# A change to a kernel

A Trainium2 kernel in raw Bass. Each change is traced through the code before it is run; then its result is given, and at the end why.

## The inputs

From the reference program:

~~~python
D_MODEL = 1024
BATCH = 1
SEQ = 256
DEPTH = 2
CHUNK = 64
Q_BLOCK = 128
HEAD_DIM = 64
ROPE_THETA = 10000.0
EPS = 1e-6
A_HEADS = 4
A_VDIM = 2 * HEAD_DIM
B_HEADS = 8
C_CHANNELS = 512
CONV_WIDTH = 31
D_HEADS = 8
LEFT_CHUNKS = 8
BAND_CHUNKS = LEFT_CHUNKS + 1
BAND = BAND_CHUNKS * CHUNK
MAX_REL = 128
D_FF = 2816
N_EXPERTS = 8
TOP_K = 2
D_FF_EXPERT = 3584
N_PAIR = DEPTH // 2
A_QK = A_HEADS * 2 * HEAD_DIM
A_V = A_HEADS * A_VDIM
B_W = B_HEADS * HEAD_DIM
D_W = D_HEADS * HEAD_DIM
EVEN_SPLITS = (A_QK, A_QK, A_V, B_W, B_W, B_W)
ODD_SPLITS = (C_CHANNELS, C_CHANNELS, D_W, D_W, D_W)
EVEN_IN = sum(EVEN_SPLITS)
ODD_IN = sum(ODD_SPLITS)
EVEN_MIX = A_V + B_W
ODD_MIX = C_CHANNELS + D_W
kernel_name = 'hybrid_streaming_diff_stickbreak_conformer_moe'
_drawn_inputs = setup_inputs
def setup_inputs(seed: int = 0) -> dict:
    key = jax.random.key(seed)
    ks = iter(jax.random.split(key, 32))
    nrm = lambda shape, scale: jax.random.normal(next(ks), shape, jnp.float32) * scale
    gain = lambda shape: 1.0 + nrm(shape, 0.02)
    P = N_PAIR
    return {
        'x': nrm((BATCH, SEQ, D_MODEL), 1.0),
        'ev_norm_mix': gain((P, D_MODEL)),
        'ev_w_in': nrm((P, D_MODEL, EVEN_IN), D_MODEL ** -0.5),
        'ev_lambda_q1': nrm((P, HEAD_DIM), 0.1),
        'ev_lambda_k1': nrm((P, HEAD_DIM), 0.1),
        'ev_lambda_q2': nrm((P, HEAD_DIM), 0.1),
        'ev_lambda_k2': nrm((P, HEAD_DIM), 0.1),
        'ev_subln': gain((P, A_VDIM)),
        'ev_w_out': nrm((P, EVEN_MIX, D_MODEL), EVEN_MIX ** -0.5),
        'ev_norm_ffn': gain((P, D_MODEL)),
        'ev_ffn_gate': nrm((P, D_MODEL, D_FF), D_MODEL ** -0.5),
        'ev_ffn_up': nrm((P, D_MODEL, D_FF), D_MODEL ** -0.5),
        'ev_ffn_down': nrm((P, D_FF, D_MODEL), D_FF ** -0.5),
        'od_norm_mix': gain((P, D_MODEL)),
        'od_w_in': nrm((P, D_MODEL, ODD_IN), D_MODEL ** -0.5),
        'od_conv_w': nrm((P, CONV_WIDTH, C_CHANNELS), CONV_WIDTH ** -0.5),
        'od_conv_b': nrm((P, C_CHANNELS), 0.02),
        'od_conv_ln_g': gain((P, C_CHANNELS)),
        'od_conv_ln_b': nrm((P, C_CHANNELS), 0.02),
        'od_rel_bias': nrm((P, D_HEADS, 2 * MAX_REL + 1), 0.2),
        'od_w_out': nrm((P, ODD_MIX, D_MODEL), ODD_MIX ** -0.5),
        'od_norm_ffn': gain((P, D_MODEL)),
        'od_router': nrm((P, D_MODEL, N_EXPERTS), D_MODEL ** -0.5),
        'od_exp_gate': nrm((P, N_EXPERTS, D_MODEL, D_FF_EXPERT), D_MODEL ** -0.5),
        'od_exp_up': nrm((P, N_EXPERTS, D_MODEL, D_FF_EXPERT), D_MODEL ** -0.5),
        'od_exp_down': nrm((P, N_EXPERTS, D_FF_EXPERT, D_MODEL), D_FF_EXPERT ** -0.5),
        'final_norm': gain((D_MODEL,)),
    }
def setup_inputs(seed=0):
    import zlib
    import numpy as np
    out = dict(_drawn_inputs(seed))
    spreads = {}
    factors = {'ev_lambda_q2': 200.0,
     'od_conv_ln_g': 27.496,
     'od_conv_ln_b': 28.6,
     'final_norm': 21.896,
     'ev_subln': 3.483,
     'ev_norm_ffn': 2.814,
     'od_rel_bias': 16.579,
     'od_norm_mix': 6.865,
     'od_conv_b': 4.141,
     'od_norm_ffn': 8.0}
    for name, (base, spread) in spreads.items():
        noise = np.random.default_rng([zlib.crc32(name.encode()), seed]).standard_normal(out[name].shape)
        drawn = base * np.exp(spread * noise) if base else spread * noise
        out[name] = jnp.asarray(drawn.astype(out[name].dtype))
    for name, factor in factors.items():
        out[name] = (out[name] * factor).astype(out[name].dtype)
    return out
~~~

## The kernel

This version passes the check below. Parts that the changes do not touch are left out, as marked.

~~~python
from contextlib import ExitStack
import numpy as np
import concourse.bass as bass
from concourse import mybir
ALU = mybir.AluOpType
ACT = mybir.ActivationFunctionType
AX = mybir.AxisListType.X
F32 = mybir.dt.float32
F32R = mybir.dt.float32r
I32 = mybir.dt.int32
U32 = mybir.dt.uint32
P = 128
SEQ = 256
T = SEQ // P
D = 1024
KD = D // P
C = 512
# ... lines 18 to 21 left out
D_FF = 2816
E_FF = 3584
N_EXP = 8
# ... lines 25 to 32 left out
RAW = 6
RING = 3
HALF = 2048
FFC = D_FF // C
EC = E_FF // C
# ... lines 38 to 41 left out
G_OIN = G_DOWN + D_FF // 256
G_OOUT = G_OIN + 10
# ... lines 44 to 70 stand in the diff
    ang = ang.reshape(T, P, half).transpose(1, 0, 2).reshape(P, T * half)
    c[:, K_COS:K_COS + T * half] = np.cos(ang)
# ... lines 73 to 80 stand in the diff
        def sb(name, shape, dt=F32, at=ctx):
            return at.enter_context(nc.sbuf_tensor(name, shape, dt))
        def sem(name):
            return ctx.enter_context(nc.semaphore(name))
        raw = sb("raw", [P, RAW, HALF])
# ... lines 86 to 99 stand in the diff
            e_lo = sb("e_lo", [P, KD, SEQ], F32R, even)
            with ExitStack() as tmp:
# ... lines 102 to 135 left out
        with ExitStack() as odd:
# ... lines 137 to 158 left out
            o_r = sb("o_r", [P, T, HEADS], F32, odd)
            bn6 = sb("bn6", [P, T, 6], F32, odd)
# ... lines 161 to 208 stand in the diff
        hi_done = sem("hi_done")
        lo_done = sem("lo_done")
        pe_half = sem("pe_half")
        S = {n: sem(n) for n in (
# ... lines 213 to 215 left out
            "lam_sum lam_exp b_z b_ln b_sp b_cum b_w b_pv b_ev mx_tr mx_hi mx_lo op_add "
# ... lines 217 to 223 stand in the diff
        n_ss = [sem(f"n_ss{i}") for i in range(NORMS + 1)]
        n_std = [sem(f"n_std{i}") for i in range(NORMS + 1)]
        n_xn = [sem(f"n_xn{i}") for i in range(NORMS)]
        n_tr = [sem(f"n_tr{i}") for i in range(NORMS)]
# ... lines 228 to 261 left out
        EG = w["od_exp_gate"][0].rearrange("e (k p) n -> p e k n", p=P)
        EU = w["od_exp_up"][0].rearrange("e (k p) n -> p e k n", p=P)
        ED = w["od_exp_down"][0].rearrange("e (b p) n -> p e b n", p=P)
        def expert_src(e, u):
            one = bass.ds(e, 1)
            if u < 4 * EC:
                m, c0, k0 = (EG, EU)[u // 2 % 2], u // 4 * C, u % 2 * 4
                return m[:, one, k0:k0 + 4, c0:c0 + C].rearrange("p e k n -> p (e k) n"), 4
            b0 = 2 * (u - 4 * EC)
            return ED[:, one, b0:b0 + 2, :].rearrange("p e b n -> p (e b) n"), 2
        def gm(j, u):
            return j * JOB + (G_MOE + u)
        block = ctx.enter_context(nc.Block())
        @block.sync
        def _(sp_):
            def load_half(g, s, src, k):
                if not isinstance(g, int) or g >= RAW:
                    sp_.wait_ge(lo_done, g - (RAW - 1))
                    if not isinstance(g, int):
# ... lines 281 to 287 stand in the diff
            for g in range(RAW):
                load_half(g, g % RAW, *static_src(g))
            for i, name in enumerate(("ev_lambda_q1", "ev_lambda_k1", "ev_lambda_q2", "ev_lambda_k2")):
                sp_.dma_start(lam_in[:, i, :], w[name].broadcast_to([P, HD])).then_inc(S["lam_ld"], 16)
            sp_.dma_start(subln[:], w["ev_subln"].broadcast_to([P, P])).then_inc(S["sub_in"], 16)
            for g in range(RAW, G_OIN + RAW):
                load_half(g, g % RAW, *static_src(g))
            sp_.wait_ge(S["f_add"], 4)
            for r0, rn, name in ((0, TAPS, "od_conv_w"), (TAPS, 1, "od_conv_b"),
                                 (TAPS + 1, 1, "od_conv_ln_g"), (TAPS + 2, 1, "od_conv_ln_b")):
                src = w[name][0] if rn > 1 else w[name]
                sp_.dma_start(conv_row[r0:r0 + rn, :], src).then_inc(S["crow_in"], 16)
            sp_.dma_start(rel_in[:], w["od_rel_bias"][0]).then_inc(S["rel_ld"], 16)
            sp_.wait_ge(S["rel_rv"], 2)
            sp_.dma_start(rel_dram.ap(), rel_rev[:]).then_inc(S["rel_st"], 16)
            sp_.wait_ge(S["rel_st"], 16)
            hankel = bass.AP(rel_dram, 0, [[1, P], [3 * P, HEADS], [1, SEQ]])
            sp_.dma_start(bias[:], hankel).then_inc(S["bias_in"], 16)
            for g in range(G_OIN + RAW, G_MOE):
                load_half(g, g % RAW, *static_src(g))
            for u in range(RAW):
                load_half(G_MOE + u, (G_MOE + u) % RAW, *expert_src(0, u))
# ... lines 310 to 329 stand in the diff
            def link(ins):
                chain[0] += 1
                ins.then_inc(S["act_chain"], 1)
                act.wait_ge(S["act_chain"], chain[0])
            def hi(g, s, landed):
                act.wait_ge(raw_in[s], landed)
                if not isinstance(g, int) or g >= RING:
                    act.wait_ge(pe_half, g - (RING - 1))
                r = (s % RING)
                act.copy(whi[:, r, :], raw[:, s, :]).then_inc(hi_done, 1)
# ... lines 340 to 451 left out
            for t in range(T):
# ... lines 453 to 455 left out
                for s in range(HEADS):
                    src = ps[:, 0 if t == 0 else 2:, :].rearrange("p b c -> p (b c)")[:, s * n_k:(s + 1) * n_k]
# ... lines 458 to 470 left out
            act.copy(o_hi[:, 0:4, :], cv[:]).then_inc(S["c_hi"], 1)
# ... lines 472 to 475 left out
            for g in range(G_OOUT, G_MOE):
# ... lines 477 to 528 stand in the diff
            chain = [0]
            def link(ins):
                chain[0] += 1
                ins.then_inc(S["dve_chain"], 1)
                dve.wait_ge(S["dve_chain"], chain[0])
            def lo(g, s):
                dve.wait_ge(hi_done, g + 1)
                r = s % RING
                dve.tensor_tensor(wlo[:, r, :], raw[:, s, :], whi[:, r, :].bitcast(F32),
                                  ALU.subtract).then_inc(lo_done, 1)
            def lo_static(g):
                lo(g, g % RAW)
            def norm_rstd(n, junk):
                for t in range(T):
                    dve.tensor_tensor_reduce(out=junk[:, t, :], in0=x[:, t, :], in1=x[:, t, :], scale=1.0,
                                             scalar=0.0, op0=ALU.mult, op1=ALU.add,
                                             accum_out=ss[:, n, t:t + 1]).then_inc(n_ss[n], 1)
                dve.wait_ge(n_std[n], 1)
                link(dve.reciprocal(rstd[:, n, :], std[:, n, :]))
# ... lines 548 to 760 left out
            dve.tensor_tensor(o_lo[:, 0:4, :], cv[:], o_hi[:, 0:4, :].bitcast(F32), ALU.subtract).then_inc(S["c_lo"], 1)
            for t in range(T):
                dve.wait_ge(S["od_hi"], t + 1)
                tt = slice(t * P, (t + 1) * P)
                dve.tensor_tensor(o_lo[:, 4:8, tt], ps[:, 4 + t, :].rearrange("p (k s) -> p k s", k=4),
                                  o_hi[:, 4:8, tt].bitcast(F32), ALU.subtract).then_inc(S["od_lo"], 1)
            for g in range(G_OOUT, G_MOE):
                lo_static(g + RING)
                q = g - G_OOUT
                if q % 2:
                    n = q // 2
                    dve.wait_ge(pe_half, g + 1)
                    residual(n, (2 * n, 2 * n + 1), S["oo_add"])
# ... lines 774 to 786 stand in the diff
            link(dve.tensor_copy(logit[:], ps[:, 0:T, 0:N_EXP]))
# ... lines 788 to 790 left out
            for t in range(T):
                last = dve.max_index(topi[:, t, :], top[:, t, :], logit[:, t, :])
# ... lines 793 to 799 stand in the diff
            link(last)
            dve.tensor_tensor(sel[:], hot[:, :, 0, :], hot[:, :, 1, :], ALU.add).then_inc(S["sel_s"], 1)
            dve.wait_ge(S["g_exp"], 2)
# ... lines 803 to 809 stand in the diff
            for t in range(T):
                last = dve.scalar_tensor_tensor(out=comb[:, t, 0:N_EXP], in0=hot[:, t, 1, :], scalar=gate[:, t, 2:3],
# ... lines 812 to 814 left out
            dve.wait_ge(S["cnt_mm"], 1)
            for t in range(T):
                last = dve.scalar_tensor_tensor(out=slot[:, t, 0:N_EXP], in0=ps[:, 2 + t, 0:N_EXP], scalar=1.0,
# ... lines 818 to 892 stand in the diff
            def mm3(dst, a_hi, a_lo, b_hi, b_lo, start, stop):
                pe.matmul(dst, a_hi, b_hi, start=start, stop=False)
                pe.matmul(dst, a_hi, b_lo, start=False, stop=False)
                return pe.matmul(dst, a_lo, b_hi, start=False, stop=stop)
            def half_cols(g, r, a_hi, a_lo, k0, kn, banks, wd, start, stop, rows):
                pe.wait_ge(lo_done, g + 1)
                bh, bl = cols_view(whi[:, r, :], kn), cols_view(wlo[:, r, :], kn)
                for t, rs in enumerate(rows):
                    for k in range(kn):
                        last = mm3(ps[:, banks[t], 0:wd], a_hi[:, k0 + k, rs], a_lo[:, k0 + k, rs],
                                   bh[:, k, :], bl[:, k, :], start and k == 0, stop and k == kn - 1)
                last.then_inc(pe_half, 1)
            def half_rows(g, r, a_hi, a_lo, b0, banks, first, final, rows):
                pe.wait_ge(lo_done, g + 1)
                bh, bl = cols_view(whi[:, r, :], 2), cols_view(wlo[:, r, :], 2)
                for t, rs in enumerate(rows):
                    for k in range(2):
                        for h in range(2):
                            hs = slice(h * C, (h + 1) * C)
                            last = mm3(ps[:, banks[t][h], :], a_hi[:, b0 + k, rs], a_lo[:, b0 + k, rs],
                                       bh[:, k, hs], bl[:, k, hs], first and k == 0, final and k == 1)
                last.then_inc(pe_half, 1)
            BOTH = [slice(0, P), slice(P, SEQ)]
            def turn4(dst_bank, src_of, done, n=4):
                for i in range(n):
                    last = pe.transpose(ps[:, dst_bank, i * P:(i + 1) * P], src_of(i), ident)
                last.then_inc(done, 1)
            def norm_turn(n):
                for b in range(2 * T):
# ... lines 922 to 928 stand in the diff
            pe.wait_ge(n_lo[0], 2 * T)
# ... lines 930 to 938 left out
            for i in range(8):
# ... lines 940 to 942 left out
                c0 = (0, C, 3 * C, 4 * C)[part]
# ... lines 944 to 946 left out
            def scores(t, kT, extra, done):
                n_k = P * (t + 1)
                per = C // n_k
                for b in range(HEADS // per):
                    bank = (0 if t == 0 else 2) + b
# ... lines 952 to 1105 left out
            for b2 in range(2):
                for b in range(2):
                    for t in range(T):
                        blk = 2 * b2 + b
# ... lines 1110 to 1123 left out
            pe.wait_ge(S["r_lo_s"], 1)
# ... lines 1125 to 1129 left out
            last.then_inc(S["r_mm"], 1)
            pe.wait_ge(S["sel_s"], 1)
            lexc = cst[:, K_LEXC:K_LEXC + P]
            pe.matmul(ps[:, 2, 0:N_EXP], lexc, sel[:, 0, :], start=True, stop=True)
            pe.matmul(ps[:, 3, 0:N_EXP], ones, sel[:, 0, :], start=True, stop=False)
# ... lines 1135 to 1193 stand in the diff
        'od_w_out', 'od_norm_ffn', 'od_router', 'od_exp_gate', 'od_exp_up', 'od_exp_down', 'final_norm']
# ... lines 1195 to 1209 left out
~~~

## The check

Each version is built for the chip and then run in the instruction-level simulator with its race detector on. The run must end, and the outputs must be finite and agree with the reference within bounds. A version can fail by a data race, a semaphore race, a deadlock, NaN or inf, wrong values, a read of memory that it has not written, or a refusal by the build. The simulator fills memory that was never written with NaN and refuses most reads of bytes that still belong to an earlier tile.

## Change 1, to the kernel above

~~~diff
--- before.py
+++ after.py
@@ -44,27 +44,26 @@
 G_MOE = G_OOUT + 4
 JOB = 6 * EC
 assert JOB % RAW == 0 and JOB % RING == 0 and G_MOE % RING == 0
-OVERFLOW = 3
-JOBS = N_EXP + OVERFLOW
-K_IDENT, K_NTRI, K_DMASK, K_LEXC, K_ONES, K_IOTA, K_NONES = (P * i for i in range(7))
-K_IOTA8 = P * 7
-K_COS = K_IOTA8 + 8
+LEAD = 2
+K_IDENT, K_IOTA, K_IOTA8 = 0, P, 3 * P
+K_KEPT = K_IOTA8 + 8
+K_NTRI, K_DMASK, K_LEXC, K_ONES, K_NONES, K_FLIP, K_ROW = (P * i for i in range(7))
+K_COL = K_ROW + P
+K_COS = K_COL + SEQ
 K_SIN = K_COS + T * 32
-K_ROW = K_SIN + T * 32
-K_COL = K_ROW + P
-K_FLIP = K_COL + SEQ
-K_ALL = K_FLIP + P
+K_ALL = K_SIN + T * 32
 def constants():
-    c = np.zeros((P, K_ALL), np.float32)
+    kept, c = np.zeros((P, K_KEPT), np.float32), np.zeros((P, K_ALL), np.float32)
     p, i = np.arange(P)[:, None], np.arange(P)[None, :]
-    c[:, K_IDENT:K_IDENT + P] = p == i
+    kept[:, K_IDENT:K_IDENT + P] = p == i
+    kept[:, K_IOTA:K_IOTA + SEQ] = np.arange(SEQ)
+    kept[:, K_IOTA8:K_IOTA8 + 8] = np.arange(8)
     c[:, K_NTRI:K_NTRI + P] = np.where(p >= i, -1.0, 0.0)
     c[:, K_DMASK:K_DMASK + P] = np.where(p >= i, NEG, 0.0)
     c[:, K_LEXC:K_LEXC + P] = p < i
     c[:, K_ONES:K_ONES + P] = 1.0
-    c[:, K_IOTA:K_IOTA + P] = i
     c[:, K_NONES:K_NONES + P] = -1.0
-    c[:, K_IOTA8:K_IOTA8 + 8] = np.arange(8)
+    c[:, K_FLIP:K_FLIP + P] = p + i == P - 1
     half = HD // 2
     freq = (np.float32(10000.0) ** (-np.arange(half, dtype=np.float32) * np.float32(2.0) / np.float32(HD)))
     ang = np.arange(SEQ, dtype=np.float32)[:, None] * freq.astype(np.float32)[None, :]
@@ -73,8 +72,7 @@
     c[:, K_SIN:K_SIN + T * half] = np.sin(ang)
     c[:, K_ROW:K_ROW + P] = i < CHUNK
     c[:, K_COL:K_COL + SEQ] = np.where(np.arange(SEQ) >= SEQ - CHUNK, NEG, 0.0)
-    c[:, K_FLIP:K_FLIP + P] = p + i == P - 1
-    return c
+    return np.concatenate([kept, c], axis=1)
 def trunk(nc, w, out):
     ctx = ExitStack()
     with ctx:
@@ -86,14 +84,16 @@
         whi = sb("whi", [P, RING, HALF], F32R)
         wlo = sb("wlo", [P, RING, HALF], F32R)
         x = sb("x", [P, T, D])
-        cst = sb("cst", [P, K_ALL])
+        kept = sb("kept", [P, K_KEPT])
         gains_row = sb("gains_row", [4 * KD, P])
         gains = sb("gains", [P, 4, KD])
         ss = sb("ss", [P, 5, T])
         std = sb("std", [P, 5, T])
         rstd = sb("rstd", [P, 5, T])
         eps = sb("eps", [P, 1])
-        ident = cst[:, K_IDENT:K_IDENT + P]
+        ident = kept[:, K_IDENT:K_IDENT + P]
+        layers = ExitStack()
+        cst = sb("cst", [P, K_ALL], F32, layers)
         ones = cst[:, K_ONES:K_ONES + P]
         with ExitStack() as even:
             e_hi = sb("e_hi", [P, KD, SEQ], F32R, even)
@@ -161,48 +161,43 @@
             bn2 = sb("bn2", [P, T, 2], F32, odd)
             bsd = sb("bsd", [P, T], F32, odd)
             brs = sb("brs", [P, T], F32, odd)
+        layers.close()
         with ExitStack() as moe:
             with ExitStack() as tmp:
+                sb("cst_still", [P, K_ALL], F32, tmp)
                 m_hi = sb("m_hi", [P, KD, SEQ], F32R, tmp)
                 m_lo = sb("m_lo", [P, KD, SEQ], F32R, tmp)
+                m_full = sb("m_full", [P, 2 * T, C], F32, tmp)
+                m_xn = sb("m_xn", [P, T, D], F32, tmp)
+                gain_row = sb("gain_row", [P, D], F32, tmp)
+                router = sb("router", [P, KD, N_EXP], F32, tmp)
+                r_hi = sb("r_hi", [P, KD, N_EXP], F32R, tmp)
+                r_lo = sb("r_lo", [P, KD, N_EXP], F32R, tmp)
+                logit = sb("logit", [P, T, N_EXP], F32, tmp)
+                top = sb("top", [P, T, 8], F32, tmp)
+                topi = sb("topi", [P, T, 8], U32, tmp)
+                topf = sb("topf", [P, T, 8], F32, tmp)
+                gate = sb("gate", [P, T, 4], F32, tmp)
+                hot = sb("hot", [P, T, 2, N_EXP], F32, tmp)
+                sel = sb("sel", [P, T, N_EXP], F32, tmp)
             with ExitStack() as tmp:
-                ea_hi = sb("ea_hi", [P, E_FF // P, P], F32R, tmp)
-                ea_lo = sb("ea_lo", [P, E_FF // P, P], F32R, tmp)
-            sb("moe_tmp", [P, 2 * E_FF], F32, moe)
+                ea_hi = sb("ea_hi", [P, E_FF // P, SEQ], F32R, tmp)
+                ea_lo = sb("ea_lo", [P, E_FF // P, SEQ], F32R, tmp)
             with ExitStack() as tmp:
-                m_full = sb("m_full", [P, 2 * T, C], F32, tmp)
-            with ExitStack() as tmp:
-                y_hi = sb("y_hi", [P, D], F32R, tmp)
-                y_lo = sb("y_lo", [P, D], F32R, tmp)
-            sb("moe_tmp2", [P, 2 * D], F32, moe)
-            m_xn = sb("m_xn", [P, T, D], F32, moe)
-            h_hi = sb("h_hi", [P, T, D], F32R, moe)
-            h_lo = sb("h_lo", [P, T, D], F32R, moe)
-            g_hi = sb("g_hi", [P, KD, P], F32R, moe)
-            g_lo = sb("g_lo", [P, KD, P], F32R, moe)
-            e_s = sb("e_s", [P, C], F32, moe)
-            e_a = sb("e_a", [P, C], F32, moe)
-            gain_row = sb("gain_row", [P, D], F32, moe)
-            router = sb("router", [P, KD, N_EXP], F32, moe)
-            r_hi = sb("r_hi", [P, KD, N_EXP], F32R, moe)
-            r_lo = sb("r_lo", [P, KD, N_EXP], F32R, moe)
-            pick = sb("pick", [P, T, P], F32, moe)
-            pick_r = sb("pick_r", [P, T, P], F32R, moe)
-            put_r = sb("put_r", [P, T, P], F32R, moe)
-            logit = sb("logit", [P, T, N_EXP], F32, moe)
-            top = sb("top", [P, T, 8], F32, moe)
-            topi = sb("topi", [P, T, 8], U32, moe)
-            topf = sb("topf", [P, T, 8], F32, moe)
-            gate = sb("gate", [P, T, 4], F32, moe)
-            hot = sb("hot", [P, T, 2, N_EXP], F32, moe)
-            sel = sb("sel", [P, T, N_EXP], F32, moe)
-            comb = sb("comb", [P, T, JOBS + 1], F32, moe)
-            slot = sb("slot", [P, T, JOBS + 1], F32, moe)
-            over = sb("over", [P, 4, N_EXP], F32, moe)
-            over_w = sb("over_w", [P, OVERFLOW, N_EXP], F32, moe)
-            over_t = sb("over_t", [P, OVERFLOW, 6, N_EXP], F32, moe)
-            jobs_f = sb("jobs_f", [P, 16], F32, moe)
-            jobs_i = sb("jobs_i", [P, 16], I32, moe)
+                fin_x = sb("fin_x", [P, T, D], F32, tmp)
+            sb("moe_tmp", [P, 4 * E_FF], F32, moe)
+            y_hi = sb("y_hi", [P, D], F32R, moe)
+            y_lo = sb("y_lo", [P, D], F32R, moe)
+            h_all = sb("h_all", [P, T, D], F32, moe)
+            g_hi = sb("g_hi", [P, KD, SEQ], F32R, moe)
+            g_lo = sb("g_lo", [P, KD, SEQ], F32R, moe)
+            e_a = sb("e_a", [P, 2, C], F32, moe)
+            pick = sb("pick", [P, T, SEQ], F32, moe)
+            put_r = sb("put_r", [P, 2, T, P], F32R, moe)
+            comb = sb("comb", [P, T, N_EXP], F32, moe)
+            slot = sb("slot", [P, T, N_EXP + 1], F32, moe)
+            over_f = sb("over_f", [P, 16], F32, moe)
+            over_i = sb("over_i", [P, 16], I32, moe)
         ps = ctx.enter_context(nc.psum_tensor("ps", [P, 8, C], F32))
         rel_dram = nc.dram_tensor("rel_scratch", (HEADS, 3 * P), F32, kind="Internal")
         raw_in = [sem(f"raw_in{s}") for s in range(RAW)]
@@ -217,7 +212,7 @@
             "f_silu f_gfree f_ufree f_tr f_hi f_lo f_add "
             "oi_ev u_mul u_tr u_ev cw_tr cw_ev conv_step conv_done ct_tr ct_bn ct_sd cn_done cb_tr c_act c_hi c_lo "
             "rel_rv ot_tr ot_ev o_sc o_mx o_ex o_tr o_tev o_pv o_norm od_tr od_hi od_lo oo_add uz "
-            "h_full h_hi_s h_lo_s r_hi_s r_lo_s r_mm cnt_mm sel_s route g_exp pk pk_r ga_mm ga_hi ga_lo pt_mm pt_ev "
+            "h_full r_hi_s r_lo_s r_mm cnt_mm sel_s route g_exp pk ga_mm ga_hi ga_lo pt_mm pt_ev "
             "e_silu e_ufree e_tr e_hi e_lo y_hi_s y_lo_s sc_mm sc_add fin_n load_turn dve_chain act_chain final_ok "
         ).split()}
         NORMS = 4
@@ -281,7 +276,8 @@
                         sp_.sem_inc(S["load_turn"], 1)
                 sp_.dma_start(cols_view(raw[:, s, :], k), src).then_inc(raw_in[s], 16)
             sp_.dma_start(x[:], w["x"][0].rearrange("(t p) d -> p t d", p=P)).then_inc(S["x_in"], 16)
-            sp_.dma_start(cst[:], w["cst"]).then_inc(S["cst_in"], 16)
+            sp_.dma_start(kept[:], w["cst"][:, 0:K_KEPT]).then_inc(S["cst_in"], 16)
+            sp_.dma_start(cst[:], w["cst"][:, K_KEPT:K_KEPT + K_ALL]).then_inc(S["cst_in"], 16)
             for i, name in enumerate(("ev_norm_mix", "ev_norm_ffn", "od_norm_mix", "od_norm_ffn")):
                 sp_.dma_start(gains_row[i * KD:(i + 1) * KD, :],
                               w[name][0].rearrange("(k p) -> k p", p=P)).then_inc(S["row_in"], 16)
@@ -310,20 +306,34 @@
             sp_.wait_ge(S["oo_add"], 4)
             sp_.dma_start(gain_row[:], w["od_norm_ffn"].broadcast_to([P, D])).then_inc(S["grow_in"], 16)
             sp_.dma_start(router[:], w["od_router"][0].rearrange("(k p) e -> p k e", p=P)).then_inc(S["router_in"], 16)
-            sp_.wait_ge(S["h_full"], 2)
-            sp_.dma_start(gain_row[:], w["final_norm"].rearrange("(a d) -> a d", a=1).broadcast_to([P, D])).then_inc(S["fin_in"], 16)
-            sp_.wait_ge(S["route"], 1)
-            njobs = sp_.value_load(jobs_i[0:1, JOBS + 1:JOBS + 2], min_val=N_EXP, max_val=JOBS)
-            with sp_.Fori(0, njobs) as j:
-                e = sp_.value_load(jobs_i[0:1, bass.ds(j, 1)], min_val=0, max_val=N_EXP - 1)
-                for u in range(RAW, JOB):
-                    load_half(gm(j, u), (G_MOE + u) % RAW, *expert_src(e, u))
-                e2 = sp_.value_load(jobs_i[0:1, bass.ds(j + 1, 1)], min_val=0, max_val=N_EXP - 1)
-                for u in range(RAW):
-                    load_half(gm(j, JOB + u), (G_MOE + u) % RAW, *expert_src(e2, u))
+            def load_rest(j, e, u0, u1):
+                for u in range(u0, u1):
+                    load_half(gm(j, u), (G_MOE + u) % RAW, *expert_src(e, u % JOB))
+            with sp_.Fori(0, N_EXP - 1) as j:
+                load_rest(j, j, RAW, JOB)
+                load_rest(j, j + 1, JOB, JOB + RAW)
+            load_rest(N_EXP - 1, N_EXP - 1, RAW, JOB)
+            load_rest(N_EXP - 1, 0, JOB, JOB + RAW - 1)
+            sp_.wait_ge(S["ga_mm"], 4 * (N_EXP + 1))
+            sp_.dma_start(h_all[:, 0, :], w["final_norm"].rearrange("(a d) -> a d", a=1).broadcast_to([P, D])).then_inc(S["fin_in"], 16)
+            for s in range(RAW):
+                n_loads = (G_MOE + N_EXP * JOB + RAW - 2 - s) // RAW + 1
+                sp_.wait_ge(raw_in[s], 16 * n_loads)
             sp_.wait_ge(S["final_ok"], 2)
-            sp_.dma_start(out[0].rearrange("(t p) d -> p t d", p=P), m_xn[:]).then_inc(S["out_st"], 16)
+            sp_.dma_start(out[0].rearrange("(t p) d -> p t d", p=P), fin_x[:]).then_inc(S["out_st"], 16)
             sp_.wait_ge(S["out_st"], 16)
+        def place(n, r):
+            return ((2, 6)[r % 2], 0) if n == 2 else ((4, 6)[r // 2], r % 2 * (C // 2))
+        TILE_OF = lambda n, r: r // 2 if n == 2 else 0
+        COL_OF = lambda n, r: r % 2 * C if n == 2 else r * (C // 2)
+        WIDE = lambda n: n * (C // 2)
+        def by_tiles(eng, many, body):
+            with eng.If(many > 0):
+                body(2)
+            with eng.Else():
+                body(1)
+        def many_of(eng, e):
+            return eng.value_load(over_i[0:1, bass.ds(e, 1)], min_val=0, max_val=1)
         @block.scalar
         def _(act):
             chain = [0]
@@ -477,52 +487,57 @@
                 hi_static(g + RING)
             norm_std(3)
             norm_hi(3)
-            for t in range(T):
-                act.wait_ge(S["h_full"], t + 1)
-                act.copy(h_hi[:, t, :], m_xn[:, t, :]).then_inc(S["h_hi_s"], 1)
             act.wait_ge(S["router_in"], 16)
             act.copy(r_hi[:], router[:]).then_inc(S["r_hi_s"], 1)
             act.wait_ge(S["g_exp"], 1)
             act.activation(gate[:, :, 1], gate[:, :, 0], ACT.Exp).then_inc(S["g_exp"], 1)
-            def pick_round(i):
-                act.wait_ge(S["pk"], i + 1)
-                act.copy(pick_r[:], pick[:]).then_inc(S["pk_r"], 1)
-            def gather_hi(i):
-                for h in range(2):
-                    act.wait_ge(S["ga_mm"], 2 * i + (h + 1))
-                    act.copy(g_hi[:, 4 * h:4 * h + 4, :],
-                             ps[:, 7 - 2 * h, :].rearrange("p (k s) -> p k s", k=4)).then_inc(S["ga_hi"], 1)
-            pick_round(0)
-            gather_hi(0)
+            def gather_hi(i, n):
+                for r in range(4):
+                    act.wait_ge(S["ga_mm"], 4 * i + (r + 1))
+                    c0 = 0 if n == 2 else r // 2 * SEQ
+                    act.copy(g_hi[:, 2 * r:2 * r + 2, 0:n * P],
+                             ps[:, 2 + r % 2, c0:c0 + 2 * n * P].rearrange("p (k s) -> p k s", k=2)).then_inc(S["ga_hi"], 1)
+            def step(j, u, n):
+                hi(gm(j, u + RING), (G_MOE + u + RING) % RAW, 16 * (JOB // RAW) * j + 16 * ((G_MOE + u + RING) // RAW + 1))
+                if u == 3:
+                    act.wait_ge(S["pt_mm"], j + 1)
+                    act.copy(put_r[:], ps[:, 6, :].rearrange("p (n t s) -> p n t s", n=2, t=T)).then_inc(S["pt_ev"], 1)
+                c = u // 4 if u < 4 * EC else EC
+                if u % 4 == 1 and c <= EC and u <= 4 * EC + 1:
+                    if c or not isinstance(j, int):
+                        act.wait_ge(S["e_tr"], EC * j + c)
+                    if c < EC:
+                        act.wait_ge(pe_half, gm(j, u + 1))
+                        for t in range(n):
+                            last = act.activation(e_a[:, t, :], ps[:, t, :], ACT.Silu)
+                        last.then_inc(S["e_silu"], 1)
+                    if c:
+                        b0 = 0 if c == EC else 4
+                        for t in range(n):
+                            last = act.copy(ea_hi[:, 4 * c - 4:4 * c, t * P:(t + 1) * P],
+                                            ps[:, b0 + t, :].rearrange("p (k s) -> p k s", k=4))
+                        last.then_inc(S["e_hi"], 1)
+            def steps(j, us, n):
+                for u in us:
+                    step(j, u, n)
+            def outputs_hi(j, n):
+                for r in range(4):
+                    t, c0, wd = TILE_OF(n, r), COL_OF(n, r), WIDE(n)
+                    act.wait_ge(pe_half, gm(j, JOB))
+                    if n == 2 and r >= 2:
+                        act.wait_ge(S["sc_mm"], 8 * j + 2 * (r - 1))
+                    act.copy(y_hi[:, c0:c0 + wd], ps[:, (6, 4)[t] + c0 // C, c0 % C:c0 % C + wd]).then_inc(S["y_hi_s"], 1)
             act.wait_ge(S["route"], 1)
-            njobs = act.value_load(jobs_i[0:1, JOBS + 1:JOBS + 2], min_val=N_EXP, max_val=JOBS)
-            with act.Fori(0, njobs) as j:
-                def e_hi_evac(c):
-                    act.wait_ge(S["e_tr"], EC * j + (c + 1))
-                    act.copy(ea_hi[:, 4 * c:4 * c + 4, :],
-                             ps[:, 2, :].rearrange("p (k s) -> p k s", k=4)).then_inc(S["e_hi"], 1)
-                for u in range(JOB):
-                    g = gm(j, u + RING)
-                    hi(g, (G_MOE + u + RING) % RAW, 16 * (JOB // RAW) * j + 16 * ((G_MOE + u + RING) // RAW + 1))
-                    if u == 2:
-                        act.wait_ge(S["pt_mm"], j + 1)
-                        act.copy(put_r[:], ps[:, 7, 0:SEQ].rearrange("p (t s) -> p t s", t=T)).then_inc(S["pt_ev"], 1)
-                    if u < 4 * EC and u % 4 == 1:
-                        c = u // 4
-                        act.wait_ge(pe_half, gm(j, u + 1))
-                        if c:
-                            act.wait_ge(S["e_ufree"], EC * j + c)
-                        act.activation(e_s[:], ps[:, 0, :], ACT.Silu).then_inc(S["e_silu"], 1)
-                        if c:
-                            e_hi_evac(c - 1)
-                    if u == 4 * EC + 1:
-                        e_hi_evac(EC - 1)
-                    if u == 4 * EC + 2:
-                        pick_round(j + 1)
-                    if u == 4 * EC + 5:
-                        gather_hi(j + 1)
-                act.wait_ge(pe_half, gm(j, JOB))
-                act.copy(y_hi[:], ps[:, 3:5, :].rearrange("p b c -> p (b c)")).then_inc(S["y_hi_s"], 1)
+            many = many_of(act, 0)
+            by_tiles(act, many, lambda n: gather_hi(0, n))
+            by_tiles(act, many, lambda n: steps(0, range(LEAD), n))
+            with act.Fori(0, N_EXP) as j:
+                many, many2 = many_of(act, j), many_of(act, j + 1)
+                by_tiles(act, many, lambda n: steps(j, range(LEAD, 4 * EC), n))
+                by_tiles(act, many2, lambda n: gather_hi(j + 1, n))
+                by_tiles(act, many, lambda n: steps(j, range(4 * EC, JOB), n))
+                by_tiles(act, many, lambda n: outputs_hi(j, n))
+                by_tiles(act, many2, lambda n: steps(j + 1, range(LEAD), n))
             norm_std(4)
         @block.vector
         def _(dve):
@@ -774,13 +789,8 @@
             dve.wait_ge(S["oo_add"], 4)
             norm(3)
             dve.wait_ge(S["grow_in"], 16)
-            dve.wait_ge(n_tr[3], 2 * T)
-            for t in range(T):
-                dve.tensor_tensor(m_xn[:, t, :], m_xn[:, t, :], gain_row[:], ALU.mult).then_inc(S["h_full"], 1)
-            for t in range(T):
-                dve.wait_ge(S["h_hi_s"], t + 1)
-                dve.tensor_tensor(h_lo[:, t, :], m_xn[:, t, :], h_hi[:, t, :].bitcast(F32),
-                                  ALU.subtract).then_inc(S["h_lo_s"], 1)
+            for t in range(T):
+                dve.tensor_tensor(h_all[:, t, :], m_xn[:, t, :], gain_row[:], ALU.mult).then_inc(S["h_full"], 1)
             dve.wait_ge(S["r_hi_s"], 1)
             dve.tensor_tensor(r_lo[:], router[:], r_hi[:].bitcast(F32), ALU.subtract).then_inc(S["r_lo_s"], 1)
             dve.wait_ge(S["r_mm"], 1)
@@ -793,7 +803,7 @@
             link(last)
             link(dve.tensor_copy(topf[:], topi[:]))
             dve.tensor_tensor(gate[:, :, 0], top[:, :, 1], top[:, :, 0], ALU.subtract).then_inc(S["g_exp"], 1)
-            iota8 = cst[:, K_IOTA8:K_IOTA8 + 8]
+            iota8 = kept[:, K_IOTA8:K_IOTA8 + 8]
             for t in range(T):
                 for c in range(2):
                     last = dve.tensor_scalar(hot[:, t, c, :], iota8, topf[:, t, c:c + 1], None, ALU.is_equal)
@@ -803,7 +813,6 @@
             link(dve.tensor_scalar(gate[:, :, 2], gate[:, :, 1], 1.0, None, ALU.add))
             link(dve.reciprocal(gate[:, :, 3], gate[:, :, 2]))
             link(dve.tensor_tensor(gate[:, :, 2], gate[:, :, 1], gate[:, :, 3], ALU.mult))
-            link(dve.memset(comb[:], 0.0))
             for t in range(T):
                 last = dve.tensor_scalar(comb[:, t, 0:N_EXP], hot[:, t, 0, :], gate[:, t, 3:4], None, ALU.mult)
             link(last)
@@ -818,75 +827,84 @@
                                                 in1=sel[:, t, :], op0=ALU.add, op1=ALU.mult)
             link(last)
             link(dve.tensor_scalar(slot[:, :, 0:N_EXP], slot[:, :, 0:N_EXP], -1.0, None, ALU.add))
-            link(dve.tensor_scalar(over[:, 0, :], ps[:, 4, 0:N_EXP], float(P), None, ALU.is_gt))
-            link(dve.memset(over[:, 2, :], 0.0))
-            link(dve.tensor_tensor_scan(over[:, 1, :], over[:, 0, :], over[:, 2, :], 0.0, ALU.add, ALU.add))
-            link(dve.tensor_tensor(over[:, 3, :], over[:, 1, :], over[:, 0, :], ALU.mult))
-            link(dve.memset(jobs_f[:], 0.0))
-            link(dve.tensor_copy(jobs_f[:, 0:N_EXP], iota8))
-            link(dve.tensor_scalar(jobs_f[:, JOBS + 1:JOBS + 2], over[:, 1, N_EXP - 1:N_EXP], float(N_EXP), None, ALU.add))
-            for k in range(OVERFLOW):
-                link(dve.tensor_scalar(over_w[:, k, :], over[:, 3, :], float(k + 1), None, ALU.is_equal))
-                for i in range(5):
-                    src = (iota8, comb[:, 0, 0:N_EXP], comb[:, 1, 0:N_EXP], slot[:, 0, 0:N_EXP], slot[:, 1, 0:N_EXP])[i]
-                    last = dve.tensor_tensor(over_t[:, k, i, :], src, over_w[:, k, :], ALU.mult)
-                link(last)
-                dve.tensor_reduce(jobs_f[:, N_EXP + k:N_EXP + k + 1], over_t[:, k, 0, :], AX, ALU.add)
-                dve.tensor_reduce(comb[:, :, N_EXP + k], over_t[:, k, 1:3, :], AX, ALU.add)
-                link(dve.tensor_reduce(slot[:, :, N_EXP + k], over_t[:, k, 3:5, :], AX, ALU.add))
-            link(dve.tensor_scalar(slot[:, :, N_EXP:JOBS], slot[:, :, N_EXP:JOBS], -float(P), None, ALU.add))
+            link(dve.memset(over_f[:], 0.0))
+            link(dve.tensor_scalar(over_f[:, 0:N_EXP], ps[:, 4, 0:N_EXP], float(P), None, ALU.is_gt))
+            link(dve.tensor_copy(over_i[:], over_f[:]))
             def make_pick(i):
                 for t in range(T):
-                    last = dve.tensor_scalar(pick[:, t, :], cst[:, K_IOTA:K_IOTA + P], slot[:, t, bass.ds(i, 1)],
+                    last = dve.tensor_scalar(pick[:, t, :], kept[:, K_IOTA:K_IOTA + SEQ], slot[:, t, bass.ds(i, 1)],
                                              None, ALU.is_equal)
                 last.then_inc(S["pk"], 1)
-            def gather_lo(i):
-                for h in range(2):
-                    dve.wait_ge(S["ga_hi"], 2 * i + (h + 1))
-                    dve.tensor_tensor(g_lo[:, 4 * h:4 * h + 4, :], ps[:, 7 - 2 * h, :].rearrange("p (k s) -> p k s", k=4),
-                                      g_hi[:, 4 * h:4 * h + 4, :].bitcast(F32), ALU.subtract).then_inc(S["ga_lo"], 1)
-            dve.tensor_copy(jobs_i[:], jobs_f[:]).then_inc(S["route"], 1)
+            def gather_lo(i, n):
+                for r in range(4):
+                    dve.wait_ge(S["ga_hi"], 4 * i + (r + 1))
+                    c0 = 0 if n == 2 else r // 2 * SEQ
+                    rs = slice(2 * r, 2 * r + 2)
+                    dve.tensor_tensor(g_lo[:, rs, 0:n * P], ps[:, 2 + r % 2, c0:c0 + 2 * n * P].rearrange("p (k s) -> p k s", k=2),
+                                      g_hi[:, rs, 0:n * P].bitcast(F32), ALU.subtract).then_inc(S["ga_lo"], 1)
+            def step(j, u, n):
+                lo(gm(j, u + RING), (G_MOE + u + RING) % RAW)
+                c = u // 4 if u < 4 * EC else EC
+                if u % 4 == 1 and c and u <= 4 * EC + 1:
+                    dve.wait_ge(S["e_hi"], EC * j + c)
+                    b0 = 0 if c == EC else 4
+                    for t in range(n):
+                        blk, tt = slice(4 * c - 4, 4 * c), slice(t * P, (t + 1) * P)
+                        last = dve.tensor_tensor(ea_lo[:, blk, tt], ps[:, b0 + t, :].rearrange("p (k s) -> p k s", k=4),
+                                                 ea_hi[:, blk, tt].bitcast(F32), ALU.subtract)
+                    last.then_inc(S["e_lo"], 1)
+                if u < 4 * EC and u % 4 == 3:
+                    dve.wait_ge(pe_half, gm(j, u + 1))
+                    dve.wait_ge(S["e_silu"], EC * j + (c + 1))
+                    for t in range(n):
+                        last = dve.tensor_tensor(e_a[:, t, :], ps[:, 2 + t, :], e_a[:, t, :], ALU.mult)
+                    last.then_inc(S["e_ufree"], 1)
+                if u == 8:
+                    dve.wait_ge(S["pt_mm"], j + 1)
+                    make_pick(j + 1)
+            def steps(j, us, n):
+                for u in us:
+                    step(j, u, n)
+            def outputs_lo(j, n):
+                for r in range(4):
+                    t, c0, wd = TILE_OF(n, r), COL_OF(n, r), WIDE(n)
+                    dve.wait_ge(S["y_hi_s"], 4 * j + (r + 1))
+                    dve.tensor_tensor(y_lo[:, c0:c0 + wd], ps[:, (6, 4)[t] + c0 // C, c0 % C:c0 % C + wd],
+                                      y_hi[:, c0:c0 + wd].bitcast(F32), ALU.subtract).then_inc(S["y_lo_s"], 1)
+                    if n == 2 and r >= 1:
+                        add_piece(j, n, r - 1)
+            def add_piece(j, n, r):
+                c0, wd = COL_OF(n, r), WIDE(n)
+                for t in range(T):
+                    dve.wait_ge(S["sc_mm"], 8 * j + (2 * r + t + 1))
+                    bank, b0 = place(n, r)
+                    dve.scalar_tensor_tensor(out=x[:, t, c0:c0 + wd], in0=ps[:, bank + t, b0:b0 + wd],
+                                             scalar=comb[:, t, bass.ds(j, 1)], in1=x[:, t, c0:c0 + wd],
+                                             op0=ALU.mult, op1=ALU.add).then_inc(S["sc_add"], 1)
+            dve.drain().then_inc(S["sc_add"], 1)
             make_pick(0)
-            gather_lo(0)
+            dve.drain().then_inc(S["route"], 1)
             dve.wait_ge(S["route"], 1)
-            njobs = dve.value_load(jobs_i[0:1, JOBS + 1:JOBS + 2], min_val=N_EXP, max_val=JOBS)
-            with dve.Fori(0, njobs) as j:
-                def e_lo_evac(c):
-                    dve.wait_ge(S["e_hi"], EC * j + (c + 1))
-                    dve.tensor_tensor(ea_lo[:, 4 * c:4 * c + 4, :], ps[:, 2, :].rearrange("p (k s) -> p k s", k=4),
-                                      ea_hi[:, 4 * c:4 * c + 4, :].bitcast(F32), ALU.subtract).then_inc(S["e_lo"], 1)
-                for u in range(JOB):
-                    lo(gm(j, u + RING), (G_MOE + u + RING) % RAW)
-                    if u < 4 * EC and u % 4 == 1 and u > 1:
-                        e_lo_evac(u // 4 - 1)
-                    if u < 4 * EC and u % 4 == 3:
-                        c = u // 4
-                        dve.wait_ge(pe_half, gm(j, u + 1))
-                        dve.wait_ge(S["e_silu"], EC * j + (c + 1))
-                        if c:
-                            dve.wait_ge(S["e_tr"], EC * j + c)
-                        dve.tensor_tensor(e_a[:], ps[:, 1, :], e_s[:], ALU.mult).then_inc(S["e_ufree"], 1)
-                    if u == 4 * EC + 1:
-                        e_lo_evac(EC - 1)
-                        dve.wait_ge(S["pk_r"], j + 1)
-                        make_pick(j + 1)
-                    if u == 4 * EC + 5:
-                        gather_lo(j + 1)
-                dve.wait_ge(S["y_hi_s"], j + 1)
-                dve.tensor_tensor(y_lo[:], ps[:, 3:5, :].rearrange("p b c -> p (b c)"), y_hi[:].bitcast(F32),
-                                  ALU.subtract).then_inc(S["y_lo_s"], 1)
-                for i in range(4):
-                    t, h = i // 2, i % 2
-                    dve.wait_ge(S["sc_mm"], 4 * j + (i + 1))
-                    dve.scalar_tensor_tensor(out=x[:, t, h * C:(h + 1) * C], in0=ps[:, 5 + h, :],
-                                             scalar=comb[:, t, bass.ds(j, 1)], in1=x[:, t, h * C:(h + 1) * C],
-                                             op0=ALU.mult, op1=ALU.add).then_inc(S["sc_add"], 1)
+            many = many_of(dve, 0)
+            by_tiles(dve, many, lambda n: gather_lo(0, n))
+            by_tiles(dve, many, lambda n: steps(0, range(LEAD), n))
+            with dve.Fori(0, N_EXP) as j:
+                many, many2 = many_of(dve, j), many_of(dve, j + 1)
+                by_tiles(dve, many, lambda n: steps(j, range(LEAD, 4 * EC), n))
+                by_tiles(dve, many2, lambda n: gather_lo(j + 1, n))
+                by_tiles(dve, many, lambda n: steps(j, range(4 * EC, JOB), n))
+                by_tiles(dve, many, lambda n: outputs_lo(j, n))
+                by_tiles(dve, many2, lambda n: steps(j + 1, range(LEAD), n))
+                def add_rest(n):
+                    for r in range(3 if n == 2 else 0, 4):
+                        add_piece(j, n, r)
+                by_tiles(dve, many, add_rest)
             dve.drain().then_inc(S["fin_n"], 1)
             dve.wait_ge(S["fin_n"], 1)
-            norm_rstd(4, m_xn)
+            norm_rstd(4, fin_x)
             dve.wait_ge(S["fin_in"], 16)
             for t in range(T):
-                dve.scalar_tensor_tensor(out=m_xn[:, t, :], in0=x[:, t, :], scalar=rstd[:, 4, t:t + 1], in1=gain_row[:],
+                dve.scalar_tensor_tensor(out=fin_x[:, t, :], in0=x[:, t, :], scalar=rstd[:, 4, t:t + 1], in1=h_all[:, 0, :],
                                          op0=ALU.mult, op1=ALU.mult).then_inc(S["final_ok"], 1)
         @block.tensor
         def _(pe):
@@ -922,7 +940,7 @@
                     t, h = b // 2, b % 2
                     pe.wait_ge(n_xn[n], t + 1)
                     turn4(4 + b, lambda i: XN[n][:, t, (4 * h + i) * P:(4 * h + i + 1) * P], n_tr[n])
-            pe.wait_ge(S["cst_in"], 16)
+            pe.wait_ge(S["cst_in"], 32)
             pe.wait_ge(S["row_in"], 64)
             pe.transpose(ps[:, 0, 0:4 * KD], gains_row[:], ident[0:4 * KD, 0:4 * KD]).then_inc(S["gains_tr"], 1)
             norm_turn(0)
@@ -1135,59 +1153,80 @@
             pe.matmul(ps[:, 3, 0:N_EXP], lexc, sel[:, 1, :], start=False, stop=True)
             pe.matmul(ps[:, 4, 0:N_EXP], ones, sel[:, 0, :], start=True, stop=False)
             pe.matmul(ps[:, 4, 0:N_EXP], ones, sel[:, 1, :], start=False, stop=True).then_inc(S["cnt_mm"], 1)
-            def gather(i):
-                pe.wait_ge(S["pk_r"], i + 1)
-                for h in range(2):
-                    for c in range(4):
-                        dst = ps[:, 7 - 2 * h, c * P:(c + 1) * P]
-                        cs = slice((4 * h + c) * P, (4 * h + c + 1) * P)
+            def gather(i, n):
+                pe.wait_ge(S["pk"], i + 1)
+                for r in range(4):
+                    if n == 2 and r >= 2:
+                        pe.wait_ge(S["ga_lo"], 4 * i + (r - 1))
+                    c0 = 0 if n == 2 else r // 2 * SEQ
+                    for c in range(2):
                         for t in range(T):
-                            pe.matmul(dst, h_hi[:, t, cs], pick_r[:, t, :], start=t == 0, stop=False)
-                            last = pe.matmul(dst, h_lo[:, t, cs], pick_r[:, t, :], start=False, stop=t == T - 1)
+                            last = pe.matmul(ps[:, 2 + r % 2, c0 + c * n * P:c0 + (c + 1) * n * P],
+                                             h_all[:, t, (2 * r + c) * P:(2 * r + c + 1) * P], pick[:, t, 0:n * P],
+                                             start=t == 0, stop=t == T - 1)
                     last.then_inc(S["ga_mm"], 1)
-            pe.wait_ge(S["h_lo_s"], T)
-            gather(0)
-            pe.wait_ge(S["route"], 1)
-            njobs = pe.value_load(jobs_i[0:1, JOBS + 1:JOBS + 2], min_val=N_EXP, max_val=JOBS)
-            ONE = [slice(0, P)]
-            with pe.Fori(0, njobs) as j:
-                pe.wait_ge(S["ga_lo"], 2 * j + 2)
-                for u in range(JOB):
+            def halves(j, us, n):
+                rows = [slice(t * P, (t + 1) * P) for t in range(n)]
+                for u in us:
                     g, r = gm(j, u), (G_MOE + u) % RING
+                    c, up = u // 4, u // 2 % 2
                     if u < 4 * EC:
-                        c, up = u // 4, u // 2 % 2
                         if u % 4 == 0 and c:
                             pe.wait_ge(S["e_silu"], EC * j + c)
                         if u % 4 == 2 and c:
                             pe.wait_ge(S["e_ufree"], EC * j + c)
-                        half_cols(g, r, g_hi, g_lo, u % 2 * 4, 4, (up,), C, u % 2 == 0, u % 2 == 1, ONE)
+                        half_cols(g, r, g_hi, g_lo, u % 2 * 4, 4, (2 * up, 2 * up + 1), C, u % 2 == 0, u % 2 == 1, rows)
                     else:
                         v = u - 4 * EC
-                        pe.wait_ge(S["e_lo"], EC * j + (v // 2 + 1))
-                        half_rows(g, r, ea_hi, ea_lo, 2 * v, ((3, 4),), v == 0, v == 2 * EC - 1, ONE)
-                    if u == 1:
-                        for t in range(T):
-                            last = pe.transpose(ps[:, 7, t * P:(t + 1) * P], pick[:, t, :], ident)
+                        pe.wait_ge(S["e_lo"], EC * j + (max(v // 2 + 1, EC - 1) if v == 0 else v // 2 + 1))
+                        half_rows(g, r, ea_hi, ea_lo, 2 * v, ((6, 7), (4, 5)), v == 0, v == 2 * EC - 1, rows)
+                    if u == 3:
+                        pe.wait_ge(S["sc_add"], 8 * j + 1)
+                        for n_ in range(2):
+                            for t in range(T):
+                                last = pe.transpose(ps[:, 6, (n_ * T + t) * P:(n_ * T + t + 1) * P],
+                                                    pick[:, t, n_ * P:(n_ + 1) * P], ident)
                         last.then_inc(S["pt_mm"], 1)
-                    if (u < 4 * EC and u % 4 == 1 and u > 1) or u == 4 * EC + 1:
-                        c = (u - 4) // 4 if u < 4 * EC else EC - 1
-                        pe.wait_ge(S["e_ufree"], EC * j + (c + 1))
-                        if c:
-                            pe.wait_ge(S["e_lo"], EC * j + c)
-                        turn4(2, lambda i: e_a[:, i * P:(i + 1) * P], S["e_tr"])
-                    if u == 4 * EC + 4:
-                        pe.wait_ge(S["pt_ev"], j + 1)
-                        gather(j + 1)
-                pe.wait_ge(S["y_lo_s"], j + 1)
-                for i in range(4):
-                    t, h = i // 2, i % 2
-                    if i >= 2:
-                        pe.wait_ge(S["sc_add"], 4 * j + (i - 1))
-                    if i == 0:
-                        pe.wait_ge(S["ga_lo"], 2 * j + 4)
-                    hs = slice(h * C, (h + 1) * C)
-                    pe.matmul(ps[:, 5 + h, :], put_r[:, t, :], y_hi[:, hs], start=True, stop=False)
-                    pe.matmul(ps[:, 5 + h, :], put_r[:, t, :], y_lo[:, hs], start=False, stop=True).then_inc(S["sc_mm"], 1)
+                    if u % 4 == 1 and (4 < u < 4 * EC or u == 4 * EC + 1):
+                        c = min(c, EC)
+                        pe.wait_ge(S["e_ufree"], EC * j + c)
+                        if c > 1:
+                            pe.wait_ge(S["e_lo"], EC * j + (c - 1))
+                        for t in range(n):
+                            for i in range(4):
+                                last = pe.transpose(ps[:, (0 if c == EC else 4) + t, i * P:(i + 1) * P],
+                                                    e_a[:, t, i * P:(i + 1) * P], ident)
+                        last.then_inc(S["e_tr"], 1)
+            def scatter(j, n):
+                pe.wait_ge(S["pt_ev"], j + 1)
+                for r in range(4):
+                    tile, c0, wd = TILE_OF(n, r), COL_OF(n, r), WIDE(n)
+                    bank, b0 = place(n, r)
+                    pe.wait_ge(S["y_lo_s"], 4 * j + (4 if n == 1 and r >= 2 else 2 if n == 2 and r == 1 else r + 1))
+                    if n == 2 and r >= 2:
+                        pe.wait_ge(S["sc_add"], 8 * j + (2 * r - 1))
+                    for t in range(T):
+                        pe.matmul(ps[:, bank + t, b0:b0 + wd], put_r[:, tile, t, :], y_hi[:, c0:c0 + wd],
+                                  start=True, stop=False)
+                        pe.matmul(ps[:, bank + t, b0:b0 + wd], put_r[:, tile, t, :], y_lo[:, c0:c0 + wd],
+                                  start=False, stop=True).then_inc(S["sc_mm"], 1)
+                if n == 2:
+                    pe.wait_ge(S["sc_add"], 8 * j + 9)
+            pe.wait_ge(S["h_full"], T)
+            pe.wait_ge(S["route"], 1)
+            many = many_of(pe, 0)
+            by_tiles(pe, many, lambda n: gather(0, n))
+            pe.wait_ge(S["ga_lo"], 4)
+            by_tiles(pe, many, lambda n: halves(0, range(LEAD), n))
+            with pe.Fori(0, N_EXP) as j:
+                many, many2 = many_of(pe, j), many_of(pe, j + 1)
+                by_tiles(pe, many, lambda n: halves(j, range(LEAD, 4 * EC), n))
+                pe.wait_ge(S["e_ufree"], EC * j + EC)
+                by_tiles(pe, many2, lambda n: gather(j + 1, n))
+                by_tiles(pe, many, lambda n: halves(j, range(4 * EC, JOB), n))
+                pe.wait_ge(S["ga_lo"], 4 * j + 8)
+                by_tiles(pe, many2, lambda n: halves(j + 1, range(LEAD), n))
+                by_tiles(pe, many, lambda n: scatter(j, n))
 _INS = ['x', 'ev_norm_mix', 'ev_w_in', 'ev_lambda_q1', 'ev_lambda_k1', 'ev_lambda_q2', 'ev_lambda_k2',
         'ev_subln', 'ev_w_out', 'ev_norm_ffn', 'ev_ffn_gate', 'ev_ffn_up', 'ev_ffn_down',
         'od_norm_mix', 'od_w_in', 'od_conv_w', 'od_conv_b', 'od_conv_ln_g', 'od_conv_ln_b', 'od_rel_bias',
~~~

### Trace

1. The hunks, in order.
- Constants: split into `kept` (ident, iota of 256, iota8; 392 columns) and `cst` (1280 columns); `LEAD = 2`; overflow jobs removed.
- `constants()` returns `kept` and `c` concatenated.
- `cst` moves to the stack `layers`; `ident` comes from `kept`.
- MoE buffers: `layers.close()`; router-phase tiles, `ea_hi/ea_lo` (256 wide) and `fin_x` overlay `moe_tmp`; new `h_all`, `over_f/over_i`; `slot` has 9 columns, `comb` 8.
- Semaphores `h_hi_s h_lo_s pk_r` dropped.
- Two DMAs on `cst_in`.
- SP: fixed loop over 8 experts; `final_norm` loaded into `h_all[:, 0, :]`; final `raw_in` waits.
- ACT, DVE, PE: bodies chosen by `by_tiles` (n = 1 or 2); the first two halves of expert j+1 run before the scatter of j; banks reassigned.
- `memset(comb)` removed; PE waits `cst_in` 32.

2. Space. Old MoE growth: `moe_tmp` 28 KiB, `moe_tmp2` 8, `m_xn` 8, `h_hi/h_lo` 16, `g` 8, `e` 4, `gain_row` 4, picks 3, about 80 plus `cst`. New: `moe_tmp` 4·3584·4 = 56 KiB, y 8, `h_all` 8, g 16, `e_a` 4, `pick` 2, `put_r` 2, about 96.3. Resident: `raw` 48, `whi/wlo` 48, `x` 8, `kept` 1.5, `gains_row` 0.5, about 106.5. Total about 203 KiB. The Trainium skill, SBUF — State Buffer, gives about 208 usable. In bytes: resident 49152+49152+8192+1568+512+128+120+4 = 108828; MoE 57344+8192+8192+16384+4096+2048+2048+64+72+128 = 98568; sum 207396 against about 212,800. It fits. The first overlay is 5+16+8+8+4 = 41 KiB plus about 1.3, inside 56; `ea` is 2·28·256·4 = 56 KiB exactly.

3. `cst` after `layers.close()`. `lexc` and `ones` are still read for `cnt_mm`; `cst_still` holds those bytes in the router phase. `ea_hi[:, 0:4]` covers them, first written at u=5 of j=0 after `e_tr`, which follows `cnt_mm` in PE matmul order. Closed.

4. Who writes `slot[:, :, 8]`? The printed writes are `out=slot[:, t, 0:N_EXP]` and `tensor_scalar(slot[:, :, 0:N_EXP], ...)`. In the passing code column 8 was written by `tensor_reduce(slot[:, :, N_EXP + k], ...)` with k=0; that block is removed. The passing code had `JOBS + 1` = 12 columns, with column 11 read only at njobs = 11. No printed memset of `slot` exists; the removed one was for `comb`. Lines 812 to 814 and 788 to 790 are left out, six lines, and could hold a write; none is shown.

5. The read. `if u == 8: make_pick(j + 1)` runs on every trip of `Fori(0, N_EXP)`; at j=7 the scalar is `slot[:, t, bass.ds(8, 1)]`. This occurs on every schedule that reaches j=7. Lines 812 to 814 must finish the call begun at 811, and link it, leaving at most one free line; lines 788 to 790 must produce `top` with a loop and link. Little room remains. Unless a left-out line writes it, column 8 holds another tile's data or nothing. `is_equal` against NaN yields 0, so the gather is finite; the failure is the refused read, not NaN. `over_i[8]` is covered by `memset(over_f[:], 0.0)` and the copy.

6. Load counts. EC = 2816 is not involved: `EC = 3584 // 512` = 7, JOB = 42. SP loads up to G_MOE+336+4. ACT's last `hi`: `steps(8, range(2))` gives gm(8, 4) = G_MOE+340, loaded. It waits `pe_half` ≥ G_MOE+338; PE runs halves gm(8,0), gm(8,1), giving exactly that. `n_loads` counts g ≤ G_MOE+340 with g%6 = s. Counts agree. The `landed` value assumes the form `(G_MOE+u+3)//6+1` plus 7j loads, as before.

7. `e_a` reuse. ACT at u=4c+1 waits `e_tr` ≥ 7j+c before Silu into `e_a`; PE transposes chunk c−1 at u=4c+1 after `e_ufree` ≥ 7j+c. With c=0, j+1: wait `e_tr` ≥ 7(j+1), posted at u=29. Silu reads banks 0,1; PE's next gate waits `e_silu`. At u=29 transposes write banks 0,1; the last Silu is covered through `e_ufree` 7j+7. Halves(j+1, 0) write banks 0,1 after half u=40 waited `e_lo` 7j+7. Closed.

8. Banks 2,3. `gather(j+1)` follows `e_ufree` 7j+7. For n=1, r=2 writes bank 2 columns 256:512 with no `ga_lo` wait, while ACT may read bank 2 columns 0:256 for r=0 after `ga_mm` 4i+1. PE runs r=1 on bank 3 (4 fp32 matmuls), then r=2 on bank 2; DVE's `gather_lo` r=0 also reads bank 2. The Trainium skill, PSUM — Partial Sum Buffer, states that disjoint columns of one bank and quadrant still collide. Nothing orders ACT's read of bank 2 against the r=2 matmuls. This arises at `gather(0, 1)` when expert 0 has at most 128 tokens; the mean load is 64, and at most three experts can exceed 128 strictly with 512 picks, four being impossible only at 129·4 > 512. So n=1 occurs for at least five experts, all met at or before j=7's `make_pick`.

9. Same pattern in `scatter`, n=1: `place` puts r=0 at bank 4+t columns 0:256, r=1 at columns 256:512, with no `sc_add` wait; DVE's `add_piece` for n=1 starts after its `steps(j+1)`, waiting only `sc_mm` 8j+1. PE's r=1, t=0 write to bank 4 is unordered against that read. `outputs_hi` n=1: ACT reads bank 6 columns 256:512 (r=1) while DVE reads columns 0:256 (r=0). The Trainium skill counts read against read as a collision. The passing code shows only per-bank guards, so whether the detector works per bank or per byte is not settled by it.

10. n=1, r≥2 writes banks 6,7 after `y_lo_s` 4j+4. n=2, r=1 writes 6,7 after `y_lo_s` 4j+2; r=2 waits `sc_add` 8j+3 (one initial increment, two adds of one piece). `y_hi` rewritten at r=2 after `sc_mm` 8j+2. r=3 waits 8j+5, satisfied since `add_piece(1)` follows y_lo r=2. u=3 waits `sc_add` 8j+1. The n=2 closing wait 8j+9 precedes bank 2 reuse; DVE order is outputs_lo, steps(j+1), add_rest, and `lo(gm(j+1,4))` needs `pe_half` gm(j+1,2), already posted. No cycle. For n=1, banks 4,5 rewritten at u=5 after u=3's wait.

11. `g_hi` overwrite: `gather_hi(j+1)` follows `ga_mm`, after the gate/up matmuls. With many=0, many2=1, columns are freshly written. `final_norm` into `h_all` waits `ga_mm` 36. `fin_x` over `ea` follows `sc_add` chain via `sc_mm`. `over_i` is drained before `route`.

12. Weighing. Two candidates: the unordered same-bank accesses of steps 8 and 9, met at the first n=1 gather and certain as missing order, and the unwritten `slot[:, :, 8]` read at j=7, later. The check lists bank conflicts among races, and the first one comes well before j=7. If the detector tracks bytes only, the read of step 5 decides, or the version passes if those bytes are tolerated. The forecast is a data race on bank 2.

Verdict before the run: it fails with a data race (chance of passing: 27 in 100).

### Result

The version failed with a data race.

~~~text
PsumBankConflict: PSUM bank conflict (core 0): Activation READ(ps) and the earlier PE WRITE(ps) both use PSUM bank 2, partitions 0-31, and nothing orders them: the earlier instruction is PE instruction #2016 and engine Activation is only synchronized with PE instructions through #2008.
Prior Instruction I-5450 :  PE Matmult out=[dt.float32@ps_set+1408:[[4096, 128], [1, 128]]] in=[dt.float32@pick_set+256:[[512, 128], [1, 128]], dt.float32@h_all_set+1664:[[2048, 128], [1, 128]]] start_tensor_calc=False stop_tensor_calc=True tile_size=(128, 128) tile_position=(0, 0)  update:S[ga_mm]++1
Current Instruction I-1119 : ACT TensorCopy wait:S[ga_mm]>=1 out=[dt.float32r@g_hi_set:[[2048, 128], [256, 2], [1, 128]]] in=[dt.float32@ps_set+1024:[[4096, 128], [1, 256]]]  update:S[ga_hi]++1
~~~

## Trying a fix

Step 8 found it: `ps_set+1408` is bank 2, column 384, the n = 1 gather's r = 2; ACT's `ga_mm` ≥ 1 read is r = 0. PE must await `ga_lo`, as n = 2 does. Step 9's scatter and `outputs_hi` pairs need DVE waits covering the bank's second quarter.

~~~diff
--- before.py
+++ after.py
@@ -869,5 +869,5 @@
                 for r in range(4):
                     t, c0, wd = TILE_OF(n, r), COL_OF(n, r), WIDE(n)
-                    dve.wait_ge(S["y_hi_s"], 4 * j + (r + 1))
+                    dve.wait_ge(S["y_hi_s"], 4 * j + ((r if n == 2 else r | 1) + 1))
                     dve.tensor_tensor(y_lo[:, c0:c0 + wd], ps[:, (6, 4)[t] + c0 // C, c0 % C:c0 % C + wd],
                                       y_hi[:, c0:c0 + wd].bitcast(F32), ALU.subtract).then_inc(S["y_lo_s"], 1)
@@ -877,5 +877,5 @@
                 c0, wd = COL_OF(n, r), WIDE(n)
                 for t in range(T):
-                    dve.wait_ge(S["sc_mm"], 8 * j + (2 * r + t + 1))
+                    dve.wait_ge(S["sc_mm"], 8 * j + (2 * (r if n == 2 else r | 1) + t + 1))
                     bank, b0 = place(n, r)
                     dve.scalar_tensor_tensor(out=x[:, t, c0:c0 + wd], in0=ps[:, bank + t, b0:b0 + wd],
@@ -1157,5 +1157,5 @@
                 pe.wait_ge(S["pk"], i + 1)
                 for r in range(4):
-                    if n == 2 and r >= 2:
+                    if r >= 2:
                         pe.wait_ge(S["ga_lo"], 4 * i + (r - 1))
                     c0 = 0 if n == 2 else r // 2 * SEQ
~~~

With n = 1, `ga_lo` puts both readers of r - 2 before PE's next write, and DVE starts on a shared bank only after ACT or PE has finished both quarters. No cycle appears: the n = 1 scatter and `outputs_hi` wait on none of the delayed adds, and the gather wait is the n = 2 one. Counts and space stay. The risk is step 5's column 8 of `slot`, likely set in a left-out line. Chance of passing: 77 in 100.

The patched version passed the check.

The run confirms that the three waits together leave no unordered bank use that the check finds, and that column 8 of `slot` causes no refusal; no run tested a hunk alone, and none was on a chip. The waits are real orderings, a cure. They give up, at n = 1, PE's run-ahead past r = 1 in `gather` and DVE's overlap with ACT or PE inside a shared bank. The forecast's "likely set in a left-out line" was a guess about unprinted code.

## Why change 1 failed

Two engines on one PSUM bank and quadrant need an order, even at disjoint columns: the message applies this rule, and the Trainium skill, PSUM — Partial Sum Buffer, states it. In the kernel before the change, each `h` of the gather filled its own bank, `7 - 2 * h`, before `ga_mm` rose.

By that skill page a chip raises `PSUM_COLLISION` and can return wrong data when the accesses overlap in time (not run).

The trace in hindsight. Step 8 decided it. The result settles part of step 9's doubt: the detector reports a write and a read at disjoint columns of one bank. It does not show how the detector treats read against read.

Step 5 is false in "the failure is the refused read": the patched version leaves `make_pick(j + 1)` and the printed writes of `slot` unchanged, and no read is refused. Step 5 rested on a guess about left-out lines, where column 8 is likely written; step 4 rightly shows no write, and says that those lines could hold one. Step 12's "the unwritten `slot[:, :, 8]`" rests on the same guess.

Step 12 is false in "The check lists bank conflicts among races": the check's text names a data race but no bank conflict. The result shows that a bank conflict counts as a data race.

Step 9's two further conflicts follow from the code, but the failing run stopped before either. The patched version orders them with DVE's waits on `sc_mm` and `y_hi_s`.

To carry over. When a change packs two results into halves of one PSUM bank, list per bank and quadrant every TensorE write and every ScalarE and VectorE read or write, in each branch of the tile count. Check that semaphores order every two of these accesses made by different engines, disjoint columns and read against read included.
